# A change to a kernel

A Trainium2 kernel in raw Bass. Each change is traced through the code before it is run; then its result is given, and at the end why.

## The inputs

From the reference program:

~~~python
D_MODEL = 1024
BATCH = 1
SEQ = 256
DEPTH = 2
CHUNK = 64
N_A_LAYERS = DEPTH // 2
N_B_LAYERS = DEPTH - N_A_LAYERS
EPS = 1e-6
MA_HEADS = 8
MA_QK = 64
MA_V = D_MODEL // MA_HEADS
MA_CONV = 4
MA_QK_COLS = 2 * MA_HEADS * MA_QK
MA_PROJ = MA_QK_COLS + 2 * D_MODEL + 2 * MA_HEADS
SB_HEADS = 16
SB_DIM = D_MODEL // SB_HEADS
SB_BLOCK = 128
PEER_HEADS = 8
PEER_NKEYS = 128
PEER_EXPERTS = PEER_NKEYS * PEER_NKEYS
PEER_QDIM = 256
PEER_TOPK = 16
PEER_BLOCK = 128
PLE_DIM = 256
N_MIXERS = 2
D_FF = 2816
FFN_HALF = 0.5
MLA_HEADS = 16
MLA_Q_RANK = 512
MLA_KV_RANK = 256
MLA_NOPE = 64
MLA_ROPE = 32
MLA_V = 64
ROPE_THETA = 10000.0
FOX_HEADS = 16
FOX_HEAD_DIM = 64
Q_BLOCK = 128
N_MLA_LAYERS = (DEPTH + N_MIXERS - 1) // N_MIXERS
N_FOX_LAYERS = DEPTH // N_MIXERS
_drawn_inputs = setup_inputs
def setup_inputs(seed=0):
    out = dict(first_inputs(seed))
    for name, value in second_inputs(seed + 1).items():
        if name != "x":
            out[name + "_2"] = value
    return out
def setup_inputs(seed=0):
    import zlib
    import numpy as np
    out = dict(_drawn_inputs(seed))
    spreads = {}
    factors = {'ada_b': 3.315,
     'norm_mix_g': 6.409,
     'norm_ffn_g': 4.495,
     'ma_hnorm_g': 7.991,
     'kv_ada_b': 8.0,
     'kv_norm_g': 8.0,
     'k_norm_g': 8.0,
     'sb_q_norm_g': 8.0,
     'mla_g_q_lat_2': 3.612,
     'mla_g_qn_2': 3.76,
     'mla_g_kn_2': 3.477,
     'fox_g_qn_2': 3.949,
     'fox_g_kn_2': 3.056,
     'g_ple_2': 5.648}
    for name, (base, spread) in spreads.items():
        noise = np.random.default_rng([zlib.crc32(name.encode()), seed]).standard_normal(out[name].shape)
        drawn = base * np.exp(spread * noise) if base else spread * noise
        out[name] = __import__('jax').numpy.asarray(drawn.astype(out[name].dtype))
    for name, factor in factors.items():
        out[name] = (out[name] * factor).astype(out[name].dtype)
    return out
~~~

## The kernel

This version passes the check below. Parts that the changes do not touch are left out, as marked.

~~~python
import math
from contextlib import ExitStack
import numpy as np
import concourse.bass as bass
from concourse import mybir
F32 = mybir.dt.float32
F32R = mybir.dt.float32r
I32 = mybir.dt.int32
U32 = mybir.dt.uint32
ALU = mybir.AluOpType
ACT = mybir.ActivationFunctionType
AX = mybir.AxisListType
P = 128
S = 256
NT = S // P
D = 1024
KD = D // P
TW = 512
# ... lines 19 to 21 left out
MH, MQK, MV = 8, 64, 128
SH, SD = 16, 64
# ... lines 24 to 40 left out
def build(nc, d):
    ctx = ExitStack()
    with ctx:
# ... lines 44 to 60 left out
        WHF = nc.alloc_sbuf_tensor_at("sb_w_hi_whole", [P, RING * UNIT], F32, offset=wh_at)
# ... lines 62 to 67 left out
        own_column = sb("own_column", [P, 32, 32])
        ident = sb("ident", [P, P])
        ones = sb("ones", [P, P])
        after = sb("after", [P, P])
# ... lines 72 to 77 left out
        ccol = sb("ccol", [P, KD])
        ss = sb("ss", [P, 64])
# ... lines 80 to 87 left out
        gain_cols = sb("gain_cols", [P, 108])
# ... lines 89 to 94 left out
        ARENA = 18432
        arena_at = nc.sbuf_base
        A = sb("arena", [P, ARENA])
        AR = nc.alloc_sbuf_tensor_at("sb_arena_r", [P, ARENA], F32R, offset=arena_at)
        PS = ctx.enter_context(nc.psum_tensor("ps", [P, 8, TW], F32))
        def part(start, *shape, of=None):
            n = int(np.prod(shape))
            assert start + n <= ARENA, (start, shape)
            v = (A if of is None else of)[:, start:start + n]
            if len(shape) == 2:
                v = v.rearrange("p (a b) -> p a b", b=shape[1])
            elif len(shape) == 3:
                v = v.rearrange("p (a b c) -> p a b c", b=shape[1], c=shape[2])
            elif len(shape) == 4:
                v = v.rearrange("p (a b c e) -> p a b c e", b=shape[1], c=shape[2], e=shape[3])
            return v
# ... lines 111 to 121 stand in the diff
                return MOD[:, at_:at_ + TW], c % 12 in (2, 3, 8, 9)
            return KVMOD[:, (c - 24) * TW:(c - 23) * TW], c >= 26
        STAGES = []
        def stage(kind, **kw):
            kw["kind"] = kind
            kw["n"] = len(STAGES)
            STAGES.append(kw)
        gains = []
        def norm(src, width, gain, shift=None, scale=None, dst=None, ada=()):
            gains.append((gain, width))
            stage("norm", ada=ada, src=src, width=width, gain=len(gains) - 1, shift=shift, scale=scale,
                  dst=dst or (lambda t: H[:, t, 0:width]))
        def turn(jobs):
            stage("turn", jobs=jobs)
        def linear(name, kc, tiles, width, out, fetch=None, root=None, soft=False, x=XT, of=None):
            stage("linear", weights=name, kc=kc, tiles=tiles, width=width, out=out, fetch=fetch, root=root, soft=soft,
# ... lines 138 to 140 left out
        def headnorm(heads, hd, *sides, times=None, ada=()):
            stage("headnorm", heads=heads, hd=hd, sides=sides, gain=len(gains), times=times, ada=ada)
            gains.extend((gain, heads * hd if times is not None else hd) for _, gain, _ in sides)
        column_gains = []
# ... lines 145 to 149 left out
        def model_prep(gain, soft=True, row=False):
            prep((lambda t: X[:, t, :], KD, gain, 0, 0), soft=soft, row=row)
        def model_norm(gain, shift=None, scale=None, ada=()):
            norm(lambda t: X[:, t, :], D, gain, shift, scale, ada=ada)
# ... lines 154 to 160 left out
        def ffn(name, gain, soft=True):
            model_prep(gain, soft=soft, row=True)
            stage("ffn", weights=name, soft=True)
        model_norm("norm_mix_g0", mod(0), mod(1), ada=(2, 3, 0, 1))
        m_qk, m_conv = part(0, 8, S), part(2048, 8, S)
        m_v = part(4096, NT, MH, MV + 1)
        m_o = part(6160, NT, D)
        m_h = part(8208, NT, D)
        stage("linearT", weights="ma_w_qk", tiles=2, dst=m_qk, soft=True)
        stage("mixer_in", soft=True, ada=(4, 5, 6, 7), sources=[("ma_w_g", n) for n in range(2)] +
# ... lines 171 to 182 stand in the diff
        stage("weave", loads=loads * NT, gain=len(gains), soft=True)
        gains.append(("norm_ffn_g1", D))
        def embed(i):
            model_prep(f"g_ple{i}")
            e_g, e_p = part(0, NT, D), part(2048, NT, 256)
            e_pT = part(2560, 2, S, of=AR), part(3072, 2, S, of=AR)
            linear(f"ple_gate{i}", KD, 2, TW, lambda t, j: ("sigmoid", e_g[:, t, j * TW:(j + 1) * TW]),
                   fetch=(f"p{i}", e_p, e_pT, i + 1), root=0, soft=True)
            linear(f"ple_proj{i}", 2, 2, TW,
                   lambda t, j: ("residual", X[:, t, j * TW:(j + 1) * TW], e_g[:, t, j * TW:(j + 1) * TW]),
                   soft=True, x=e_pT, of=STAGES[-1])
# ... lines 194 to 201 left out
        linear("mla_w_in", KD, 2, 400, copy_to(a_z, 400), root=0, soft=True)
# ... lines 203 to 237 left out
        back_loaded = [sem("back_loaded0"), sem("back_loaded1")]
# ... lines 239 to 259 left out
        SEM = {n: sem(n) for n in names}
# ... lines 261 to 326 left out
        for st in STAGES:
# ... lines 328 to 331 left out
            st["units"] = {"linear": st.get("tiles", 0) * st.get("kc", 0) // 2,
                           "linearT": st.get("tiles", 0) * KD // 2, "mixer_in": 18, "queries": 16,
                           "ffn": 3 * FB, "mla_in": 14, "fox_in": 25}.get(st["kind"], 0)
# ... lines 335 to 339 left out
        for st, after_ in zip(STAGES, STAGES[1:] + [{}]):
# ... lines 341 to 343 left out
        for n, st in enumerate(STAGES):
# ... lines 345 to 369 left out
        for st in STAGES[1:]:
            groups.append(groups[-1] + (not st.get("soft")))
        def at(st, name, n=0):
# ... lines 373 to 409 left out
        def picking(t, score, cand, hot, rest, h0=0, heads=PH):
            at_ = [0]
# ... lines 412 to 469 left out
        w_gains = WHF[:, 4096:4224]
# ... lines 471 to 524 left out
        gains_loaded = sem("gains_loaded")
        f_diag = part(17408, NT, P)
        def used(pos, turn=0):
            return RING + pos + 1 + turn * RING
        def split_hi(act, st, q, turn=0):
# ... lines 530 to 537 left out
        def upper_part(act, st, q, turn=0):
# ... lines 539 to 542 left out
        def split_lo(dve, st, q, turn=0):
# ... lines 544 to 546 left out
        def lower_part(eng, e, st, q, turn=0):
# ... lines 548 to 553 left out
        def _(sp):
# ... lines 555 to 567 left out
            for st in STAGES:
                units, pos = st["units"], st["unit0"]
                if st["kind"] == "queries":
                    sp.dma_start(A[:, 15488:15488 + 2 * PK], d["sub_keys0"][0]).then_inc(keys_loaded, 16)
# ... lines 572 to 599 left out
        def _(pool):
# ... lines 601 to 618 left out
            pool.affine_select(out=ident[:, :], in_=ident[:, :], compare_op=ALU.not_equal, fill=1.0,
# ... lines 620 to 622 left out
            pool.affine_select(out=after[:, :], in_=ones[:, :], compare_op=ALU.is_gt, fill=0.0,
# ... lines 624 to 626 left out
            pool.affine_select(out=upto[:, :], in_=ones[:, :], compare_op=ALU.is_ge, fill=0.0,
                               base=0, pattern=[[1, P]], channel_multiplier=-1)
            pool.affine_select(out=causal[:, :], in_=causal[:, :], compare_op=ALU.is_ge, fill=-MASKED,
                               base=P, pattern=[[-1, S]], channel_multiplier=1)
            pool.drain().then_inc(consts_ready, 1)
            def own_columns():
                pool.memset(own_column[:, :, :], 0.0)
                pool.drain()
# ... lines 635 to 663 stand in the diff
                    pool.sem_inc(SEM["claimed"], 1)
                for r in range(8 * PSLOTS):
                    w, n = r // PSLOTS, r % PSLOTS
                    layer, t, kind = window(w)
                    if r == 0:
# ... lines 669 to 676 left out
                    if r == 12:
                        claim("gains_turned", 1)
                    if r == 2 * PSLOTS:
                        claim("row_spread", len(KEPT))
# ... lines 681 to 700 left out
            def queries(st):
# ... lines 702 to 715 left out
            for st in STAGES:
                if st["kind"] == "weave":
                    weave(st)
                elif st["kind"] == "mla_in":
                    mla_in(st)
                elif st["kind"] == "fox_in":
                    fox_in(st)
                elif st["kind"] == "queries":
                    queries(st)
                elif st.get("next"):
                    for q in range(st["next"]["split_before"]):
                        lower_part(pool, nc.gpsimd, st["next"], q)
# ... lines 728 to 736 stand in the diff
            hidden(0, 0)
            with eng.Fori(0, (FB - 2) // 2) as i:
                for b in range(2):
                    for q in range(3):
# ... lines 741 to 745 left out
        def _(pe):
            mm, tr = nc.tensor.matmul, nc.tensor.transpose
# ... lines 748 to 750 left out
            def keep_warm(products, bank=7):
                for _ in range(products):
                    mm(PS[:, bank, :], warm[:, 0:P], warm[:, :], start=True, stop=True)
# ... lines 754 to 828 left out
            def products(st, n):
                pairs = spare_banks(st)
                bank = pairs[n % len(pairs)][0]
                if n >= len(pairs):
                    pe.wait_ge(SEM["parts_ready"], at(st, "parts_ready", n - len(pairs) + 1))
                for u in range(KD // 2):
                    product(st, n, u, bank)
            def product(st, n, u, bank):
# ... lines 837 to 839 left out
                for k in range(2):
                    kk = 2 * u + k
# ... lines 842 to 845 left out
            def whole(st, n):
                pairs = spare_banks(st)
                if n >= len(pairs):
                    pe.wait_ge(SEM["whole_taken"], at(st, "whole_taken", n - len(pairs) + 1))
                pe.wait_ge(SEM["parts_ready"], at(st, "parts_ready", n + 1))
                k, c = SUMS + CHUNKS, st["ada"][n]
                mm(PS[:, pairs[n % len(pairs)][1], :], groups_sum[0:k, c:c + 1].to_broadcast([k, P]), PARTIAL[0:k, n % 2, :],
                   start=True, stop=True).then_inc(SEM["whole_ready"], 1)
# ... lines 854 to 1038 left out
            def headnorm(st):
                modulations(st)
            def turn(st):
                transposes(st, st["jobs"])
            def norm(st):
# ... lines 1044 to 1049 left out
                if not st["ada"]:
                    keep_warm(4)
            def mlstm(st):
                q_of = lambda h: m_conv[(h % 2) * MQK:(h % 2 + 1) * MQK, h // 2, :]
                k_of = lambda h: m_conv[(h % 2) * MQK:(h % 2 + 1) * MQK, MH // 2 + h // 2, :]
                def scores(h):
# ... lines 1056 to 1058 left out
                    mm(PS[:, b, 0:S], ident[0:MH, h:h + 1].to_broadcast([MH, P]), g_m[0:MH, :],
                       start=True, stop=True).then_inc(SEM["decay_spread"], 1)
                    mm(PS[:, 2 + b, 0:S], k_of(h)[:, 0:P], q_of(h), start=True, stop=True)
                    mm(PS[:, 2 + b, S:S + P], k_of(h)[:, P:S], q_of(h)[:, P:S], start=True, stop=True
                       ).then_inc(SEM["scores_ready"], 1)
                scores(0)
# ... lines 1065 to 1074 stand in the diff
                        pe.wait_ge(SEM["pv_taken"], at(st, "pv_taken", h - 1))
                    mm(PS[:, 4 + b, 0:MV + 1], m_p[:, b, 0:P], m_v[:, 0, h, :], start=True, stop=True)
# ... lines 1077 to 1082 stand in the diff
                        pe.wait_ge(SEM["turned_taken1"], at(st, "turned_taken1", n - 5))
                    elif 12 <= n < 14:
                        pe.wait_ge(SEM[f"score_out{n - 12}"], at(st, f"score_out{n - 12}", 1))
                    elif n >= 14:
                        pe.wait_ge(SEM["turned_taken0"], at(st, "turned_taken0", n - 5))
                def key_products(t, b0, bank):
                    for b in range(b0, b0 + 8):
                        for n, (a, c) in enumerate(PASSES):
                            ins = mm(PS[:, bank + (b - b0) // 4, (b % 4) * P:(b % 4 + 1) * P],
# ... lines 1092 to 1096 left out
                for q in range(16):
                    j, u = divmod(q, 4)
                    w = [x.rearrange("p (k n) -> p k n", n=TW) for x in unit_of(st, q)]
                    for b in range(4):
# ... lines 1101 to 1109 left out
                        elif u == 3:
# ... lines 1111 to 1117 left out
                products(st, 0)
# ... lines 1119 to 1121 left out
                for n in range(1, len(st["ada"])):
                    products(st, n)
                    whole(st, n - 1)
                whole(st, len(st["ada"]) - 1)
            def weave(st):
                def gather(w, k):
                    layer, t, kind = window(w)
# ... lines 1129 to 1141 stand in the diff
                            mm(PS[:, 3, :], ident[:, 32 * r:32 * r + 1].to_broadcast([P, P]), KEPT_ROWS[:, :], start=True, stop=True
                               ).then_inc(SEM["row_spread"], 1)
                    if kind == 0:
                        if k == 8:
                            pe.wait_ge(SEM["picked"], at(st, "picked", (0, 1, 3, 5)[w // 2]))
                            tr(PS[:, 2, 0:P], EXPERTF[:, t, :], ident[:, :]).then_inc(SEM["list_turned"], 1)
                        return
                    if k == 0:
                        pe.wait_ge(SEM["weights_ready"], w // 2 + 1)
                        tr(PS[:, 2, P:2 * P], WEIGHTS[:, t, :], ident[:, :]).then_inc(SEM["weights_turned"], 1)
# ... lines 1152 to 1157 left out
                    for c in range(2):
                        for g in range(TICK):
                            ins = mm(PS[32 * g:32 * g + 32, c, :], WIDE[:, k, g, :],
# ... lines 1161 to 1164 left out
                def chain(t):
                    turns, cols, units = 14 * t, 12 * t, st["unit0"] + len(st["loads"]) // NT * t
# ... lines 1167 to 1176 left out
                    def column(x=w_xT):
                        nonlocal cols, units
                        pe.wait_ge(SEM["tile_taken"], turns)
                        if cols >= 3:
                            pe.wait_ge(SEM["col_taken"], cols - 2)
                        for u in range(4):
                            pe.wait_ge(w_loaded[units % RING], (units // RING + 1) * 16)
# ... lines 1184 to 1189 left out
                    def scores(g):
# ... lines 1191 to 1197 left out
                        for b in range(t, -1, -1):
                            for pair in range(HG // 2):
                                for odd in range(2):
                                    rows, at_ = slice(odd * SD, odd * SD + SD), (pair * (t + 1) + b) * P
# ... lines 1202 to 1279 left out
                    pe.wait_ge(w_loaded[units % RING], (units // RING + 1) * 16)
# ... lines 1281 to 1405 left out
        def _(act):
# ... lines 1407 to 1412 left out
            act.dma_start(ccol[:, :], d["c"]).then_inc(cond_loaded, 16)
# ... lines 1414 to 1419 left out
            f(ccol[:, :], ccol[:, :], ACT.Silu).then_inc(SEM["cond_ready"], 1)
            act.dma_start(bias8[0:MH, :], d["ma_b_if"]).then_inc(inputs_loaded, 16)
# ... lines 1422 to 1434 left out
            def prep(st):
# ... lines 1436 to 1439 left out
                for p in st["parts"]:
                    for c in range(p["chunks"]):
                        act.wait_ge(SEM["chunk_turned"], at(st, "chunk_turned", n + 1))
                        f(XT[0][:, p["xt"] + c, :], PS[:, st["bank0"] + n % 4, n // 4 * S:(n // 4 + 1) * S], ACT.Copy,
                          scale=gain_cols[:, p["gain"] + c:p["gain"] + c + 1]).then_inc(SEM["chunk_hi"], 1)
# ... lines 1445 to 1454 left out
            def roots_spread(st, bank):
                if st["row_of"]:
                    act.wait_ge(SEM["rs_spread"], at(st["row_of"], "rs_spread", 1))
                    f(rs_row[:, :], PS[:, bank, 0:S], ACT.Copy).then_inc(SEM["row_ready"], 1)
# ... lines 1459 to 1510 left out
            def log_sigmoid_in(m, pre, a, e):
# ... lines 1512 to 1515 left out
                f(e[0:m, :], e[0:m, :], ACT.Ln, bias=1.0).then_inc(SEM["log_out"], 1)
# ... lines 1517 to 1554 left out
            def taken(st, jobs):
                n = 0
                for _, chunks, width, dst in jobs:
                    for t in range(NT):
                        for c0 in range(0, chunks, 4):
                            if n % 2 == 0 or isinstance(dst, tuple):
                                c1 = min(c0 + 4, chunks)
                                act.wait_ge(SEM["turned"], at(st, "turned", n + 1))
                                f((dst[0] if isinstance(dst, tuple) else dst)[0:width, c0:c1, t * P:(t + 1) * P],
                                  PS[0:width, n % 8, 0:(c1 - c0) * P].rearrange("p (a b) -> p a b", b=P),
                                  ACT.Copy).then_inc(SEM["turned_taken0"], 1)
# ... lines 1566 to 1573 left out
            def norm(st):
# ... lines 1575 to 1580 left out
                for t in range(NT):
                    f(st["dst"](t), st["src"](t), ACT.Square, accum_out=ss[:, t:t + 1])
                    act.drain()
                    f(rms[:, t:t + 1], ss[:, t:t + 1], ACT.Sqrt, scale=1.0 / w, bias=eps[:, 0:1]
# ... lines 1585 to 1588 left out
            def headnorm(st):
                if st["gain"] + 1 < len(gains):
                    load_gain(st["gain"] + 1)
                n, m = st["heads"] * st["hd"], NT * st["heads"]
                src = st["sides"][0][0]
                for t in range(NT):
                    f(H[:, t, 0:n], heads_of(src, t, n), ACT.Square).then_inc(SEM["sq_ready"], 1)
                act.wait_ge(SEM["sum_ready"], at(st, "sum_ready", NT))
                f(rms[:, 0:m], ss[:, 0:m], ACT.Sqrt, scale=1.0 / st["hd"], bias=eps[:, 0:1]).then_inc(SEM["rms_ready"], 1)
                modulations(st)
            def mlstm(st):
                act.wait_ge(SEM["rowsT_ready"], at(st, "rowsT_ready"))
                f(m_floor, PS[:, 5, 0:NT * MH].rearrange("p (a b) -> p a b", b=MH), ACT.Exp
                  ).then_inc(SEM["floor_ready"], 1)
# ... lines 1603 to 1612 stand in the diff
                ins.then_inc(SEM["h_in_psum"], 1)
            def gains_in():
                row = 0
                for name, n in column_gains:
                    act.dma_start(w_gains[row:row + n, :], d[name].rearrange("(k p) -> k p", p=P)
                                  ).then_inc(gains_loaded, 16)
                    row += n
                for name in ("k_norm_g", "sb_q_norm_g"):
                    for c in range(2):
                        act.dma_start(w_gains[row:row + 1, c * SD:(c + 1) * SD], d[name].unsqueeze(0)
                                      ).then_inc(gains_loaded, 16)
                    row += 1
                for name, n in WOVEN_GAINS:
                    act.dma_start(w_gains[row:row + n, :], d[name].rearrange("(k p) -> k p", p=P)
                                  ).then_inc(gains_loaded, 16)
                    row += n
# ... lines 1629 to 1635 stand in the diff
            def queries(st):
                def query_taken(n):
                    if n % 4 == 3:
                        act.wait_ge(unit_used, used(st["unit0"] + n))
                    else:
                        act.wait_ge(SEM["bank_ready"], at(st, "bank_ready", n // 4 * 3 + n % 4 + 1))
                    src = PS[:, QUERY_BANK[n], 0:S]
                    if n >= 8:
                        f(QUERY_RAW[:, n, :], src, ACT.Copy)
                    f(QUERY[0][:, n, :], src, ACT.Copy).then_inc(SEM["turned_taken0"], 1)
                def scores_taken(half, bank, b):
                    act.wait_ge(SEM["scored"], at(st, "scored", 2 * half + bank % 2 + 1))
                    return f(SCORE[:, b:b + 4, :], PS[:, bank, :].rearrange("p (a b) -> p a b", b=P), ACT.Copy)
# ... lines 1649 to 1655 left out
                f(KEYS[0], KEYS_RAW, ACT.Copy).then_inc(SEM["sub_hi"], 1)
# ... lines 1657 to 1681 left out
            def part_of(st, n):
                act.wait_ge(unit_used, used(chunk_at(st, n, 3)))
                if n >= 2:
                    act.wait_ge(SEM["whole_ready"], at(st, "whole_ready", n - 1))
                pairs = spare_banks(st)
                f(PARTIAL[0:SUMS, n % 2, :], PS[0:SUMS, pairs[n % len(pairs)][0], :], ACT.Copy).then_inc(SEM["parts_ready"], 1)
            def modulated(st, n):
                pairs = spare_banks(st)
                c = st["ada"][n]
                dst, is_scale = modulation(c)
                rows = slice(0, P)
                if c in KEPT:
                    rows = slice(32 * KEPT.index(c), 32 * KEPT.index(c) + 1)
                    dst = KEPT_ROWS[rows, :]
                act.wait_ge(SEM["whole_ready"], at(st, "whole_ready", n + 1))
                f(dst, PS[rows, pairs[n % len(pairs)][1], :], ACT.Copy, bias=1.0 if is_scale else 0.0
                  ).then_inc(SEM["whole_taken"], 1)
            def modulations(st, first=0, end=None):
                end = len(st["ada"]) if end is None else end
                for n in range(first, end):
                    part_of(st, n)
                    if n > first:
                        modulated(st, n - 1)
                if end > first:
                    modulated(st, end - 1)
            def weave(st):
# ... lines 1708 to 1710 left out
                def gather(w, k):
                    layer, t, kind = window(w)
                    if w == 0 and k == 4:
                        act.wait_ge(SEM["gains_turned"], 1)
                        f(gain_cols[:, 0:70], PS[:, 3, 0:70], ACT.Copy)
# ... lines 1716 to 1729 stand in the diff
                            act.wait_ge(SEM["row_spread"], r + 1)
                            f(modulation(c)[0], PS[:, 3, :], ACT.Copy).then_inc(SEM["row_moved"], 1)
                    if kind == 0 and k == 0 and w:
                        if w == 4:
                            act.wait_ge(SEM["normed"], 2)
                        elif w == 6:
# ... lines 1736 to 1743 left out
                def chain(t):
                    turns, cols, units = 14 * t, 12 * t, st["unit0"] + len(st["loads"]) // NT * t
                    def stats(n):
                        act.wait_ge(SEM["x_ready"], 2 * t + n + 1)
                        f(H[:, t, :], X[:, t, :], ACT.Square, accum_out=ss[:, ROOT:ROOT + 1])
# ... lines 1749 to 1751 left out
                    def taken(dst, jobs=2, gain=1.0):
                        nonlocal turns
                        for b in range(jobs):
                            act.wait_ge(SEM["tile_turned"], turns + 1)
                            f(dst[:, 4 * b:4 * b + 4, :], PS[:, 3 + turns % 2, :].rearrange("p (a b) -> p a b", b=P),
                              ACT.Copy, scale=gain).then_inc(SEM["tile_taken"], 1)
                            turns += 1
                    def moved_in(dst, which, b, turn_):
                        for c in range(4):
                            scale, shift = moved(4 * b + c)[which]
                            ins = f(dst[:, 4 * b + c, :], PS[:, 3 + turn_ % 2, c * P:(c + 1) * P], ACT.Identity,
                                    scale=scale, bias=shift)
                        return ins
                    def column(dst):
                        nonlocal cols, units
                        units += 4
                        act.wait_ge(unit_used, used(units - 1))
                        if dst is not None:
                            f(dst, PS[:, 5 + cols % 3, :], ACT.Copy).then_inc(SEM["col_taken"], 1)
                        cols += 1
                    def soft(g):
# ... lines 1773 to 1778 left out
                        f(x, x, ACT.Ln, bias=1.0).then_inc(SEM["soft_ready"], 1)
# ... lines 1780 to 1814 left out
                    for g in range(4):
# ... lines 1816 to 1822 left out
                        f(H[:, t, g * 256:(g + 1) * 256], PS[:, 7, 0:256], ACT.Copy).then_inc(SEM["values_taken"], 1)
# ... lines 1824 to 1843 left out
                    for b in range(4):
                        if b == 3:
                            act.wait_ge(unit_used, used(units))
# ... lines 1847 to 1856 left out
            def block_taken(st, n, t, dst, root):
# ... lines 1858 to 1862 left out
                f(dst, src, ACT.Copy, scale=tok_rs[:, 2 * root + t:2 * root + t + 1]).then_inc(SEM[f"bank_free{t}"], 1)
            def heads_taken(st, first, dst, width, gain, groups=8):
                for n in range(first, first + groups, 2):
                    act.wait_ge(SEM["turned"], at(st, "turned", n + 1))
                    t, h0 = n % 8 // 4, n % 4 * 4
                    f(dst[0:width, h0:h0 + 4, t * P:(t + 1) * P],
                      PS[0:width, n % 4, :].rearrange("p (a b) -> p a b", b=P), ACT.Copy,
                      scale=gain_cols[0:width, gain:gain + 1]).then_inc(SEM["turned_taken0"], 1)
# ... lines 1871 to 1875 left out
            def mla_in(st):
# ... lines 1877 to 1896 left out
                for t in range(NT):
                    ins = f(rms[:, t * AH:(t + 1) * AH], ss[:, t * AH:(t + 1) * AH], ACT.Sqrt, scale=1.0 / MLA_D,
                            bias=pe_bias[:, t:t + 1])
# ... lines 1900 to 1916 left out
                f(rms[:, 32:64], ss[:, 32:64], ACT.Sqrt, bias=eps_of[:, 0:1]).then_inc(SEM["rms_ready"], 1)
                load_table(ACT.Exp)
                exps(STAGES[st["n"] + 1], 0)
            def fox_in(st):
# ... lines 1921 to 1934 left out
                f(rms[:, 0:32], ss[:, 0:32], ACT.Sqrt, scale=1.0 / FOX_D, bias=eps[:, 0:1]).then_inc(SEM["rms_ready"], 1)
# ... lines 1936 to 1946 left out
                f(f_q[:, :, :, FOX_D:FOX_D + 1], ss[:, 32:64].rearrange("p (t h o) -> p t h o", t=NT, o=1), ACT.Sqrt,
                  bias=eps_of[:, 1:2]).then_inc(SEM["rms_ready"], 1)
# ... lines 1949 to 1989 left out
            def ffn(st):
                def hidden(fb, i):
# ... lines 1992 to 1994 left out
                    if fb == FB - 1:
                        act.wait_ge(unit_used, used(st["unit0"] + 3 * fb - 1))
                        f(f_low[:, b, 0, :], PS[:, 2 * b, S:2 * S], ACT.Copy).then_inc(SEM["hidden_low"], 1)
                    else:
                        act.wait_ge(unit_used, used(st["unit0"] + (1 if fb == 0 else 3 * fb), i))
                        f(f_low[:, b], PS[:, 2 * b:2 * b + 2, S:2 * S], ACT.Copy).then_inc(SEM["hidden_low"], 1)
                    act.wait_ge(SEM["hidden_gate"], at(st, "hidden_gate", fb + 1) + 2 * i)
                    f(f_gate[:, b, :], f_gate[:, b, :], ACT.Silu).then_inc(SEM["hidden_silu"], 1)
                    if fb == FB - 1:
                        act.wait_ge(unit_used, used(st["unit0"] + 3 * fb))
                        f(f_low[:, b, 1, :], PS[:, 2 * b + 1, S:2 * S], ACT.Copy).then_inc(SEM["hidden_low"], 1)
                    act.wait_ge(SEM["hidden_raw"], at(st, "hidden_raw", fb + 1) + 2 * i)
                    f(f_hidden[0][:, b, :], f_raw[:, b, :], ACT.Copy).then_inc(SEM["hidden_hi"], 1)
                ffn_schedule(act, lambda q, i: split_hi(act, st, q, i), hidden)
                ahead(st)
            parts = dict(prep=prep, norm=norm, linear=linear, linearT=linearT, mixer_in=mixer_in, mlstm=mlstm,
                         headnorm=headnorm, turn=turn, queries=queries,
# ... lines 2012 to 2022 left out
        def _(dve):
# ... lines 2024 to 2082 left out
            def linear(st):
# ... lines 2084 to 2087 left out
                for j in range(st["tiles"]):
# ... lines 2089 to 2092 left out
                    for t in range(NT):
                        what, dst, *gate = st["out"](t, j)
                        if what == "residual" or (what == "copy" and t == 1):
# ... lines 2096 to 2108 left out
                            elif gate[0] is None:
                                tt(dst, dst, src, ALU.add).then_inc(SEM["x_added"], 1)
                            else:
# ... lines 2112 to 2115 left out
                                tt(dst, dst, tmp, ALU.add).then_inc(SEM["x_added"], 1)
# ... lines 2117 to 2151 left out
            def mixer_in(st):
# ... lines 2153 to 2171 left out
                for q in range(1, 16):
# ... lines 2173 to 2179 left out
                    if q == 14:
                        dve.wait_ge(SEM["rowsT_ready"], at(st, "rowsT_ready", 1))
                        cp(m_rT, PS[:, 4, 0:NT * MH].rearrange("p (a b) -> p a b", b=MH)).then_inc(SEM["rows_taken"], 1)
# ... lines 2183 to 2202 left out
            def norm(st):
# ... lines 2204 to 2222 left out
                for c in range(0 if st["n"] else 2):
                    dve.wait_ge(SEM["whole_taken"], at(st, "whole_taken", 3 + c))
                    cols = slice(c * TW, (c + 1) * TW)
# ... lines 2226 to 2232 left out
            def headnorm(st):
                heads, hd, times = st["heads"], st["hd"], st["times"]
                n, m, src = heads * hd, NT * heads, st["sides"][0][0]
                for t in range(NT):
                    dve.wait_ge(SEM["sq_ready"], at(st, "sq_ready", t + 1))
                    v.tensor_reduce(out=ss[:, t * heads:(t + 1) * heads],
                                    in_=H[:, t, 0:n].rearrange("p (h e) -> p h e", e=hd), axis=AX.X, op=ALU.add
                                    ).then_inc(SEM["sum_ready"], 1)
                r = rs[:, 0:m]
                dve.wait_ge(SEM["rms_ready"], at(st, "rms_ready", 1))
                v.reciprocal(r, rms[:, 0:m])
                dve.drain()
                for t in range(NT):
                    x = heads_of(src, t, n).rearrange("p (h e) -> p h e", e=hd)
                    tt(x, x, r[:, t * heads:(t + 1) * heads].unsqueeze(2).to_broadcast([P, heads, hd]), ALU.mult)
                dve.drain()
                gain_wait(st)
                for t in range(NT):
                    x = heads_of(src, t, n)
                    tt(x, x, GAIN[:, st["gain"] % 2, 0:n], ALU.mult)
                dve.drain()
                for t in range(NT):
                    x = heads_of(src, t, n)
                    tt(x, x, times[:, t, :], ALU.mult)
            def mlstm(st):
                def exponent(h):
                    b = h % 2
                    dve.wait_ge(SEM["decay_spread"], at(st, "decay_spread", h + 1))
                    for s in range(2):
                        cols = slice(0, S) if s == 0 else slice(S, S + P)
# ... lines 2263 to 2362 left out
            def queries(st):
# ... lines 2364 to 2377 left out
                dve.wait_ge(SEM["back_ready"], len(BACKGROUND))
# ... lines 2379 to 2385 left out
            def weave(st):
# ... lines 2387 to 2423 left out
                def last_mix_in():
                    dve.wait_ge(SEM["mix_free"], 4 * PSLOTS)
                    for c in range(2):
                        cols = slice(c * TW, (c + 1) * TW)
                        tt(H[:, 1, cols], PS[:, c, :], mod(5)[:, cols], ALU.mult)
                        dve.drain()
                        tt(X[:, 1, cols], X[:, 1, cols], H[:, 1, cols], ALU.add).then_inc(SEM["x_ready"], 1)
                def mix_in(t, layer):
# ... lines 2432 to 2435 left out
                    tt(X[:, t, :], X[:, t, :], H[:, t, :], ALU.add).then_inc(SEM["x_ready"], 1)
                def chain(t):
# ... lines 2438 to 2443 left out
                    def norm(shift, scale):
# ... lines 2445 to 2452 left out
                        tt(h, h, shift, ALU.add).then_inc(SEM["normed"], 1)
# ... lines 2454 to 2502 left out
                    for j in range(2):
                        dve.wait_ge(unit_used, used(st["unit0"] + len(st["loads"]) // NT * t + 24 + 4 * j + 3))
                        cols = slice(j * TW, (j + 1) * TW)
# ... lines 2506 to 2582 left out
            def mla_in(st):
# ... lines 2584 to 2594 left out
                for t in range(NT):
                    sums(st, t + 1, H[:, t, :], ss[:, t * AH:(t + 1) * AH], NOPE).then_inc(SEM["sum_ready"], 1)
# ... lines 2597 to 2619 left out
            def fox_in(st):
# ... lines 2621 to 2629 left out
                for t in range(NT):
                    sums(st, t + 1, H[:, t, :], ss[:, t * AH:(t + 1) * AH], FOX_D).then_inc(SEM["sum_ready"], 1)
# ... lines 2632 to 2641 left out
                for t in range(NT):
                    sums(st, 3 + t, H[:, t, :], ss[:, 32 + t * AH:48 + t * AH], FOX_D).then_inc(SEM["sum_ready"], 1)
# ... lines 2644 to 2710 left out
            def ffn(st):
# ... lines 2712 to 2738 left out
                for c in range(2):
# ... lines 2740 to 2743 left out
                    for t in range(NT):
                        x = X[:, t, c * TW:(c + 1) * TW]
                        stt(x, PS[:, 4 + 2 * t + c, :], 0.5, x, ALU.mult, ALU.add).then_inc(SEM["x_added"], 1)
            parts = dict(prep=prep, norm=norm, linear=linear, linearT=linearT, mixer_in=mixer_in, mlstm=mlstm,
                         headnorm=headnorm, turn=lambda st: taken(st, st["jobs"]), queries=queries,
# ... lines 2749 to 2839 left out
~~~

## The check

Each version is built for the chip and then run in the instruction-level simulator with its race detector on. The run must end, and the outputs must be finite and agree with the reference within bounds. A version can fail by a data race, a semaphore race, a deadlock, NaN or inf, wrong values, a read of memory that it has not written, or a refusal by the build. The simulator fills memory that was never written with NaN and refuses most reads of bytes that still belong to an earlier tile.

## Change 1, to the kernel above

~~~diff
--- before.py
+++ after.py
@@ -111,11 +111,10 @@
         PARTIAL = part(14464, 2, TW)
         CHUNKS = 28
         SUMS = 97
-        BACKGROUND = (24, 25, 26, 27, 12, 13, 14, 15)
-        EARLY_CHUNKS = 6
-        KEPT = (18, 19, 20, 21)
-        BACK_SLOT = [part(16384 + 1024 * n, 2, TW) for n in range(2)]
-        BACK_TMP = own_column[:, :, :].rearrange("p a b -> p (a b)")
+        BACKGROUND = (24, 25, 26, 27)
+        KEPT = (18, 19)
+        BACK_SLOT = [A[:, 16384 + 1024 * n:17408 + 1024 * n] for n in range(2)]
+        BACK_SUM = own_column[:, :, :].rearrange("p a b -> p (a b)")
         def modulation(c):
             if c < 24:
                 at_ = c % 12 * TW
@@ -171,12 +170,12 @@
               [("ma_w_vo", n) for n in range(16)])
         STAGES[-2]["ahead"] = STAGES[-1]
         STAGES[-1]["split_before"] = 2
-        stage("mlstm", ada=(8, 9, 10, 11, 18, 19))
-        headnorm(MH, MV, (m_h, "ma_hnorm_g", 1.0), times=m_o, ada=(20, 21))
+        stage("mlstm", ada=(8, 9, 10, 11, 12, 13, 14, 15))
+        headnorm(MH, MV, (m_h, "ma_hnorm_g", 1.0), times=m_o, ada=(18, 19))
         turn([(lambda t, k: m_h[:, t, k * P:(k + 1) * P], KD, P, XT)])
         linear("ma_w_out", KD, 2, TW, residual(mod(2)), soft=True)
         model_norm("norm_ffn_g0", mod(3), mod(4), ada=(16, 17))
-        stage("queries", weights="peer_w_q0", ada=(22, 23), soft=True)
+        stage("queries", weights="peer_w_q0", ada=(20, 21, 22, 23), soft=True)
         loads = [("kv_w", n, UNIT) for n in range(16)] + [("sb_w_q", n, UNIT) for n in range(8)] + \
                 [("sb_w_out", n, UNIT) for n in range(8)] + [("peer_w_q1", n, UNIT) for n in range(16)] + \
                 [("sub_keys1", 0, 2 * PK)]
@@ -635,29 +634,28 @@
                 pool.affine_select(out=own_column[:, :, :], in_=own_column[:, :, :], compare_op=ALU.not_equal, fill=1.0,
                                    base=0, pattern=[[1, 32], [-1, 32]], channel_multiplier=0)
                 pool.drain().then_inc(consts_ready, 1)
-            def background(first, end):
+            def background():
+                units = 4 * len(BACKGROUND)
                 def load(n):
-                    c, u = BACKGROUND[n // 4], n % 4
-                    pool.dma_start(BACK_SLOT[n % 2], d["ada_w1"][4 * (c - 12) + u].rearrange("p (k n) -> p k n", n=TW)
-                                   ).then_inc(back_loaded[n % 2], 16)
-                for n in range(4 * first, 4 * first + 2):
+                    pool.dma_start(BACK_SLOT[n % 2], d["ada_w1"][4 * (BACKGROUND[0] - 12) + n]).then_inc(back_loaded[n % 2], 16)
+                for n in range(2):
                     load(n)
-                for n in range(4 * first, 4 * end):
-                    total = modulation(BACKGROUND[n // 4])[0]
+                for n in range(units):
+                    u, slot = n % 4, BACK_SLOT[n % 2]
                     pool.wait_ge(back_loaded[n % 2], 16 * (n // 2 + 1))
-                    for k in range(2):
-                        kk = n % 4 * 2 + k
-                        pool.tensor_scalar(BACK_TMP[:, k * TW:(k + 1) * TW] if kk else total, BACK_SLOT[n % 2][:, k, :],
-                                           ccol[:, kk:kk + 1], None, ALU.mult)
+                    by_row = lambda x: x.rearrange("p (k n) -> p k n", n=TW)
+                    pool.tensor_tensor(by_row(slot if u else BACK_SUM), by_row(slot),
+                                       ccol[:, 2 * u:2 * u + 2].unsqueeze(2).to_broadcast([P, 2, TW]), ALU.mult)
                     pool.drain()
-                    if n + 2 < 4 * end:
+                    if u:
+                        pool.tensor_tensor(BACK_SUM, BACK_SUM, slot, ALU.add)
+                        pool.drain()
+                    if n + 2 < units:
                         load(n + 2)
-                    for k in range(2):
-                        if n % 4 + k:
-                            pool.tensor_tensor(total, total, BACK_TMP[:, k * TW:(k + 1) * TW], ALU.add)
-                            pool.drain()
-                    if n % 4 == 3:
-                        pool.sem_inc(SEM["back_ready"], 1)
+                    if u == 3:
+                        pool.tensor_tensor(modulation(BACKGROUND[n // 4])[0], BACK_SUM[:, 0:TW], BACK_SUM[:, TW:2 * TW],
+                                           ALU.add)
+                        pool.drain().then_inc(SEM["back_ready"], 1)
             def weave(st):
                 def claim(name, count):
                     pool.wait_ge(SEM[name], count)
@@ -728,9 +726,7 @@
                 if st["n"] == 0:
                     pool.wait_ge(SEM["h_ready"], at(st, "h_ready", NT))
                     pool.wait_ge(SEM["cond_ready"], 1)
-                    background(0, EARLY_CHUNKS)
-                elif st["kind"] == "turn":
-                    background(EARLY_CHUNKS, len(BACKGROUND))
+                    background()
         def ffn_schedule(eng, unit, hidden):
             for q in range(5):
                 unit(q, 0)
@@ -1065,10 +1061,9 @@
                 for h in range(MH):
                     if h + 1 < MH:
                         scores(h + 1)
-                    if 0 < h <= len(st["ada"]):
+                    if 0 < h:
                         whole(st, h - 1)
-                    if h < len(st["ada"]):
-                        products(st, h)
+                    products(st, h)
                     b = h % 2
                     pe.wait_ge(SEM["probs_ready"], at(st, "probs_ready", h + 1))
                     if h >= 2:
@@ -1077,6 +1072,7 @@
                     mm(PS[:, 4 + b, 256:256 + MV + 1], m_p[:, b, P:S], m_v[:, 0, h, :], start=True, stop=False)
                     mm(PS[:, 4 + b, 256:256 + MV + 1], m_p[:, b, S:S + P], m_v[:, 1, h, :], start=False, stop=True
                        ).then_inc(SEM["pv_ready"], 1)
+                whole(st, MH - 1)
             def queries(st):
                 def bank_clear(n):
                     if 8 <= n < 12:
@@ -1129,13 +1125,16 @@
                     if w == 0 and k == 4:
                         pe.wait_ge(SEM["whole_taken"], at(st, "whole_taken"))
                         pe.wait_ge(SEM["back_ready"], len(BACKGROUND))
-                        pe.wait_ge(gains_loaded, 16 * (len(column_gains) + 14))
+                        pe.wait_ge(gains_loaded, 16 * (len(column_gains) + 12))
                         for n, x in enumerate((mod(1), KVMOD[:, D:2 * D], mod(0), KVMOD[:, 0:D])):
                             for k_ in range(KD):
-                                mm(PS[:, 3, 128 + KD * n + k_:129 + KD * n + k_], x[:, k_ * P:(k_ + 1) * P], ones[:, 0:1],
-                                   start=True, stop=True)
+                                column, cols = PS[:, 3, 128 + KD * n + k_:129 + KD * n + k_], slice(k_ * P, (k_ + 1) * P)
+                                if n % 2:
+                                    mm(column, x[:, cols], ones[:, 0:1], start=True, stop=True)
+                                else:
+                                    tr(column, x[0:1, cols], ident[0:1, 0:1])
                         tr(PS[0:64, 3, 160:164], w_head_gains[0:4, :], ident[0:4, 0:4])
-                        tr(PS[:, 3, 0:120], w_gains[0:120, :], ident[0:120, 0:120]).then_inc(SEM["gains_turned"], 1)
+                        tr(PS[:, 3, 0:104], w_gains[0:104, :], ident[0:104, 0:104]).then_inc(SEM["gains_turned"], 1)
                     if w == 0 and k == 5:
                         for r in range(len(KEPT)):
                             pe.wait_ge(SEM["row_moved"], r + 1)
@@ -1603,10 +1602,10 @@
                 for h in range(MH):
                     act.wait_ge(SEM["exponent_ready"], at(st, "exponent_ready", h + 1))
                     f(m_w[:, h % 2, :], m_w[:, h % 2, :], ACT.Exp).then_inc(SEM["exp_ready"], 1)
-                    if h < len(st["ada"]):
-                        part_of(st, h)
-                    if 0 < h <= len(st["ada"]):
+                    part_of(st, h)
+                    if 0 < h:
                         modulated(st, h - 1)
+                modulated(st, MH - 1)
             def tile_in_psum(t):
                 for c in range(2):
                     ins = f(PS[:, c, :], H[:, t, c * TW:(c + 1) * TW], ACT.Copy)
@@ -1629,7 +1628,7 @@
                 row_of_bias = row
                 for row, name in enumerate(("fox_g_qn", "fox_g_kn", "mla_g_qn", "mla_g_kn")):
                     act.dma_start(w_head_gains[row:row + 1, :], d[name][0:64].unsqueeze(0)).then_inc(gains_loaded, 16)
-                for name, first in (("ada_b1", D), ("kv_ada_b", D), ("ada_b1", 0), ("kv_ada_b", 0)):
+                for name, first in (("kv_ada_b", D), ("kv_ada_b", 0)):
                     act.dma_start(w_gains[row_of_bias:row_of_bias + KD, :],
                                   d[name][first:first + D].rearrange("(k p) -> k p", p=P)).then_inc(gains_loaded, 16)
                     row_of_bias += KD
@@ -1716,14 +1715,18 @@
                         f(gain_cols[0:64, 70:74], PS[0:64, 3, 160:164], ACT.Copy)
                         f(gain_cols[:, 74:76], PS[:, 3, 70:72], ACT.Copy)
                         f(ss[:, 0:16], PS[:, 3, 72:88], ACT.Copy)
-                        f(ss[:, 16:32], PS[:, 3, 88:104], ACT.Copy, bias=1.0)
-                        f(ss[:, 32:48], PS[:, 3, 104:120], ACT.Copy)
+                        f(ss[:, 16:24], PS[:, 3, 88:96], ACT.Copy, bias=1.0)
+                        f(ss[:, 24:32], PS[:, 3, 96:104], ACT.Copy)
+                        f(gain_cols[:, 92:100], PS[:, 3, 144:152], ACT.Copy)
                         act.drain()
-                        for n in range(4 * KD):
-                            f(gain_cols[:, 76 + n:77 + n], PS[:, 3, 128 + n:129 + n], ACT.Identity, bias=ss[:, 16 + n:17 + n])
+                        for n in range(KD):
+                            f(gain_cols[:, 76 + n:77 + n], PS[:, 3, 128 + n:129 + n], ACT.Copy, scale=ss[:, n:n + 1])
+                            for m in range(2):
+                                at_, own = 84 + 16 * m + n, 16 + KD * m + n
+                                f(gain_cols[:, at_:at_ + 1], PS[:, 3, 52 + at_:53 + at_], ACT.Identity, bias=ss[:, own:own + 1])
                         act.drain().then_inc(SEM["row_moved"], 1)
-                        for n in range(2 * KD):
-                            f(gain_cols[:, 76 + n:77 + n], gain_cols[:, 76 + n:77 + n], ACT.Copy, scale=ss[:, n:n + 1])
+                        for n in range(KD):
+                            f(gain_cols[:, 84 + n:85 + n], gain_cols[:, 84 + n:85 + n], ACT.Copy, scale=ss[:, KD + n:KD + n + 1])
                         act.drain()
                     if w == 0 and k == 5:
                         for r, c in enumerate(KEPT):
~~~

### Trace

1. The diff, hunk by hunk.
 - Names: `BACKGROUND` 8 to 4 chunks, `KEPT` 4 to 2, `BACK_SLOT` flat at arena 16384 and 17408, `BACK_TMP` becomes `BACK_SUM` over `own_column`.
 - Stages: mlstm ada gets 8..15, headnorm 18,19, queries 20..23.
 - Pool `background`: new arithmetic, `back_loaded`, `back_ready`; its second call goes.
 - PE mlstm: unconditional products, plus `whole(st, MH - 1)`.
 - PE weave: gains count 14 to 12, transposes for `mod(1)`, `mod(0)`, and 104 rows of `w_gains`.
 - ACT mlstm: unconditional parts, plus `modulated(st, MH - 1)`.
 - ACT `gains_in`: two bias DMAs go.
 - ACT weave: new arithmetic on `gain_cols` and `ss`.

2. Is every chunk still made once? Old weave-time set: background 24..27 and 12..15; ada 18,19 in mlstm, 20,21 in headnorm, 22,23 in queries. New: background 24..27, mlstm 8..15, headnorm 18,19, queries 20..23, norm 16,17 unchanged. None is lost.

3. Do the shared slots collide? `at_ = c % 12 * TW`, so 12,13 land on `mod(0)` and 14,15 on `mod(1)`. Their layer-0 reader is stage 0's norm. The mlstm stage consumes data derived from that norm, and its chunk evacuation follows it through PE. Chunks 18,19 land on `mod(3)`, which the coming `norm_ffn_g0` still reads. They are in `KEPT`, so ACT writes `KEPT_ROWS` instead. Chunks 20,21 land on `mod(4)`, also read by that norm, but they now arrive in queries. PE issues `products(st, 0)` after all 16 query units, which need that norm's output, and ACT writes after `whole_ready`. The norm's reads come first. Chunks 22,23 stay in queries as before, only later.

4. Background addresses. `4 * (BACKGROUND[0] - 12) + n` gives 48 for n=0, 56 for n=8 and 63 for n=15. The old formula gives 48..63 for chunks 24..27 as well. Slot 0 is 16384..17408 and slot 1 is 17408..18432, exactly the arena's end.

5. Background hazards. n=0: load 0 fills slot 0, the wait is 16, BACK_SUM is written from slot 0, drain, and load 2 goes to slot 0. n=1: wait 16 on the other semaphore, slot 1 is scaled in place, drain, add, drain, load 3. n=3: after load 5, KVMOD is written from the two halves, then drain increments `back_ready`. n=4 overwrites BACK_SUM only after that drain. n=15: slot 1's semaphore must reach 16*8=128, and eight loads (1,3,..,15) give 128. Each semaphore has one DMA in flight, as the Trainium skill's DMA page asks. Total `back_ready` is 4, equal to `len(BACKGROUND)` at the visible waits.

6. Are Pool operands legal? All are SBUF. `by_row` gives [P,2,512] and `ccol[:, 2u:2u+2]` broadcasts to [P,2,512]; columns 2u and 2u+1 match the old `kk`. `cond_ready` still guards `ccol`. Each drain separates dependent Pool instructions. `own_column` is scratch earlier than it was in the old second call, so later constants in Pool order are not hurt by this move.

7. mlstm schedule, as a deadlock question. PE h=0: scores 0 and 1, products 0, pv 0. h=4: scores 5, whole 3, products 4, pv 4. h=7: whole 6, products 7, pv 7, then whole 7. ACT h=0: exp, part 0. h=7: exp 7, part 7, modulated 6, then modulated 7. Part 7 needs products 7, which PE issues before pv 7. Whole 7 needs `parts_ready` 8, given by part 7. Even with one bank pair, whole 7 needs `whole_taken` 7, given by modulated 6. No cycle appears.

8. Stage boundary after mlstm. Headnorm's part 0 and part 1 overwrite PARTIAL halves without a wait on `whole_ready`, since n<2. Their last readers are whole 6 and whole 7, and ACT already waited for `whole_ready` 8 in `modulated(st, MH - 1)`. Headnorm's first whole waits for a `parts_ready` that ACT produces after modulated 7, so the spare bank has been read. ACT is strict FIFO by the TensorE page's queue note.

9. Do chunks 12..15 carry bias and the added one? `whole` uses `k = SUMS + CHUNKS` = 125 rows and column c of `groups_sum`; `CHUNKS = 28` has room for every chunk. The loads of those rows are left out. `c % 12` is 2,3 for 14,15, so `is_scale` adds 1.0. The bias DMAs for `ada_b1` are therefore rightly absent.

10. Gain rows. Norm gains keep rows 72..87; kv scale bias is 88..95; kv shift bias is 96..103. The transpose takes 0:104, all written. Removing two DMAs matches 14 to 12. ACT puts 88:96 plus 1 in `ss[16:24]` and 96:104 in `ss[24:32]`.

11. Column arithmetic. PE columns: 128..135 `mod(1)`, 136..143 kv scale, 144..151 `mod(0)`, 152..159 kv shift. For n=0, m=0: `at_`=84, PSUM 136, own 16. For n=7, m=1: `at_`=107, PSUM 159, own 31. Entries 76..83 are multiplied by `ss[0:8]`, 84..91 later by `ss[8:16]`, and 92..99 are plain copies. This equals the old result. `row_moved` increments only after the final PSUM reads drain.

12. New transposes. `mod` chunks now hold the whole value in every partition, so row 0 is enough, while KVMOD still holds per-partition partials and keeps the sum by `ones`. Input [1,128], identity [1,1], output [128,1] agree, all fp32. By the skill's PSUM page, clearing written-bits leaves data, and no group here accumulates. The wait on `whole_taken` orders ACT's writes before them.

13. `KEPT` loop. r=0 waits `row_moved` 1, r=1 waits 2; ACT waits `row_spread` 1 and 2; Pool claims `len(KEPT)`=2. The matmul reads all rows of KEPT_ROWS. Rows between 0 and 32 were never written by ACT in the old version either, so a wider initialisation must exist, though it is left out. Rows 64 and 96 then rest on it.

14. Queries with four chunks. PE loops `range(1, len(st["ada"]))`: products 1, whole 0, products 2, whole 1, products 3, whole 2, then whole 3. ACT's call there is left out; the helper `modulations` is general in length. Unit positions shift in the ring, and the positions are computed from stage data in unseen lines.

15. Weighing: no visible fault. The riskiest new accesses are the row-0 transposes of `mod(1)` and `mod(0)`, closed by `pe.wait_ge(SEM["whole_taken"], at(st, "whole_taken"))`. Remaining doubt lies in unseen bias rows and ring positions. The forecast is a pass.

Verdict before the run: it passes the check (chance of passing: 80 in 100).

### Result

The version passed the check. It also gave the right result on a Trainium2 chip.

## Why change 1 passed

A near version deadlocked:

~~~text
DeadlockException: Deadlock detected!
simulate(): machine quiescent with 40 timeline(s) still parked — deadlock:
  core 0 I-1161: parked on SemWait { wait: SyncWait { sync_type: semaphore, id: 121, ant_name: Some("hi_ready"), wait_mode: sem_ge_imm, wait_value: Some(27), wait_reg: None }, receive_overhead_ns: 35 }
  core 0 I-13369: parked on SemWait { wait: SyncWait { sync_type: semaphore, id: 197, ant_name: Some("whole_ready"), wait_mode: sem_ge_imm, wait_value: Some(18), wait_reg: None }, receive_overhead_ns: 8 }
[cut]
~~~

From that version to this one:

~~~diff
--- before.py
+++ after.py
@@ -1062,8 +1062,7 @@
                     if h + 1 < MH:
                         scores(h + 1)
-                    if 0 < h <= len(st["ada"]):
+                    if 0 < h:
                         whole(st, h - 1)
-                    if h < len(st["ada"]):
-                        products(st, h)
+                    products(st, h)
                     b = h % 2
                     pe.wait_ge(SEM["probs_ready"], at(st, "probs_ready", h + 1))
@@ -1074,4 +1073,5 @@
                     mm(PS[:, 4 + b, 256:256 + MV + 1], m_p[:, b, S:S + P], m_v[:, 1, h, :], start=False, stop=True
                        ).then_inc(SEM["pv_ready"], 1)
+                whole(st, MH - 1)
             def queries(st):
                 def bank_clear(n):
@@ -1603,8 +1603,8 @@
                     act.wait_ge(SEM["exponent_ready"], at(st, "exponent_ready", h + 1))
                     f(m_w[:, h % 2, :], m_w[:, h % 2, :], ACT.Exp).then_inc(SEM["exp_ready"], 1)
-                    if h < len(st["ada"]):
-                        part_of(st, h)
-                    if 0 < h <= len(st["ada"]):
+                    part_of(st, h)
+                    if 0 < h:
                         modulated(st, h - 1)
+                modulated(st, MH - 1)
             def tile_in_psum(t):
                 for c in range(2):
~~~

The change gives `mlstm` eight chunks, `ada=(8, 9, 10, 11, 12, 13, 14, 15)`, for `MH` = 8 heads. Both loops deliver chunk `h - 1` one trip late, so the eighth needs a step after the loop.

In the near version the guard `0 < h <= len(st["ada"])` runs with `h` ending at 7. PE issues `products` 0 to 7 but `whole` only 0 to 6; ACT issues `part_of` 0 to 7 but `modulated` only 0 to 6. With the old six chunks, the trip `h = 6` issued `whole(st, 5)`, so those guards were enough.

The counts fit the message. The first norm has 4 chunks, `mixer_in` 4, `mlstm` 8: 16. Headnorm's second `modulated` waits for 16 + 2 = 18 on `whole_ready`. With one `whole` missing, only 17 increments can come by then. The parked wait for `whole_ready` 18 is therefore likely headnorm's; the message does not name its engine. The wait on `hi_ready` 27 is likely a follower.

In the passing version `whole(st, MH - 1)` on PE supplies that increment. `modulated(st, MH - 1)` on ACT writes chunk 15 and raises `whole_taken`. The rule, from the code: increments issued must equal the counts that `at(...)` expects from the stage's chunks.

The trace in hindsight. The forecast was right. Step 7 decided it: it ran heads 0, 4 and 7 on PE and heads 0 and 7 on ACT, and showed `whole` 7 fed by `part_of` 7 and taken by `modulated` 7. Step 8 carried this into headnorm. The trace did not say that the old guards would leave the eighth chunk out, which is the near version's fault.

Recounts agree: units 48 to 63, 16*8 = 128, 97 + 28 = 125 rows, PSUM columns 136 and 159.

Step 9 (bias rows), step 13 (initialisation of `KEPT_ROWS`) and step 14 (ACT's call in `queries`, ring positions) rested on left-out lines. The simulator pass settles those doubts for the simulator's check, and the separate chip run gave the right result.

To carry over. When a software-pipelined loop finishes item `h - 1` on trip `h` and the item count grows to the trip count, check for the step after the loop on each engine. Compare the increments issued with the totals that later stages wait for.
